# Two-layer transformer trunk: four attention groups, dense FFN, then routed experts

A Trainium2 kernel in raw Bass, and a series of changes to it. Each change is traced through the code, then its result is given.

The kernel takes 256 tokens, in two halves of 128, through two layers: attention in four groups (`ORDER`), then a dense feed-forward of six steps in layer 0 and eight routed experts of seven steps in layer 1. Dense step 1 has 256 hidden columns and every other step has 512. Each engine runs its own program, ordered against the others by counted semaphores. Feed-forward weights arrive by DMA in units of 4,096 columns of `wmem`; the scalar engine writes a rounded high copy (`high`), the vector engine replaces the raw weights by the remainder (`low`), and the tensor engine sums three products per block in PSUM. The fills named in `FILLS` take PSUM banks 6 and 7 in turn, counted by `tr_full` and `tr_free`.

## The inputs

The reference program's inputs, by name, type and shape:

~~~text
x: float32 [1, 256, 1024]
g_mix: float32 [2, 1024]
w_in: float32 [2, 1024, 2820]
b_f: float32 [2, 4]
g_q: float32 [2, 3, 64]
g_k: float32 [2, 3, 64]
swa_sinks: float32 [2, 4]
rel_bias: float32 [2, 4, 257]
g_out: float32 [2, 4, 256]
w_out: float32 [2, 1024, 1024]
g_ffn: float32 [2, 1024]
w_ff_gate: float32 [1, 1024, 2816]
w_ff_up: float32 [1, 1024, 2816]
w_ff_down: float32 [1, 2816, 1024]
w_router: float32 [1, 1024, 8]
w_exp_gate: float32 [1, 8, 1024, 3584]
w_exp_up: float32 [1, 8, 1024, 3584]
w_exp_down: float32 [1, 8, 3584, 1024]
~~~

## The kernel

This version passes the check below. Parts that the changes do not touch are left out, as marked.

~~~python
from contextlib import ExitStack
import numpy as np
import concourse.bass as bass
from concourse import mybir
ALU = mybir.AluOpType
ACT = mybir.ActivationFunctionType
AX = mybir.AxisListType
F32 = mybir.dt.float32
F32R = mybir.dt.float32r
I32 = mybir.dt.int32
ds = bass.ds
P = 128
T = 256
NT = T // P
D = 1024
KD = D // P
L = 2
H = 4
HD = 64
GW = H * HD
EPS = 1e-6
SCALE = HD ** -0.5
NEG = -1e30
FD = 2816
FE = 3584
E = 8
CLIP = 128
RB = 2 * CLIP + 1
EXT = 384
SC = 3 * P
ORDER = ["D", "A", "C", "B"]
COL0 = {"A": 0, "B": 768, "C": 1280, "D": 2048}
COLS = {"A": 768, "B": 512, "C": 768, "D": 772}
CAT = {"A": 0, "B": 1, "C": 2, "D": 3}
QK = {"B": 0, "C": 1, "D": 2}
YB = (6, 4)
UNIT = 4096
WIN = [{}, {}]
# ... lines 39 to 46 left out
HANKEL = [_at, WIN[1]["A"] + KD * COLS["A"]]
SETS = [[(8, 2, 3), (0, 1, 6)], [(4, 5, 0), (2, 3, 6)]]
HIGH = [(4, 5, 7), (1, 8, 7)]
UNITS = {g: [(0, 512, 0), (0, 512, 1)] + ([] if g == "B" else [(512, COLS[g] - 512, 0), (512, COLS[g] - 512, 1)])
         for g in ORDER}
FT = 512
QUARTERS = 4
FILLS = [("x", i) for i in range(4)]
# ... lines 55 to 63 left out
FILL = {name: n for n, name in enumerate(FILLS)}
NFILL = len(FILLS)
assert NFILL % 2 == 0
PUNIT = {}
# ... lines 68 to 70 left out
NPU = len(PUNIT)
NPF = NPU + 2
SUSE = {n: i for i, n in enumerate(["Dsum", "D", "Az", "Aw", "C", "B", "out"])}
NSU = len(SUSE)
C_ID, C_UP, C_NEGLOW = 0, 128, 128 + 257
C_AMASK = C_NEGLOW + 256
C_ANEG, C_CAUSAL, C_BLOCK = C_AMASK + SC, C_AMASK + 2 * SC, C_AMASK + 3 * SC
C_ALIBI = C_AMASK + 4 * SC
C_IOTA = C_ALIBI + H * SC
C_REV = C_IOTA + P
C_ALL = C_REV + E
G_MIX, G_FFN, G_OUT, G_Q, G_K = 0, L * KD, 2 * L * KD, 3 * L * KD, 3 * L * KD + 3 * L
G_ALL = G_K + 3 * L
NORMED = {(g, u): n for n, (g, u) in enumerate((g, u) for g in ORDER if g != "A" for u in range(2))}
SOFT = [g for g in ORDER if g != "A"]
R_DIFF, R_MASK, R_ALL = 14, 15, 25
# ... lines 87 to 106 left out
def trunk(nc, x_in, g_mix, w_in, b_f, g_q, g_k, swa_sinks, rel_bias, g_out, w_out, g_ffn,
          w_ff_gate, w_ff_up, w_ff_down, w_router, w_exp_gate, w_exp_up, w_exp_down, consts, out):
    with ExitStack() as ctx:
        def sb(name, shape, dt=F32):
            return ctx.enter_context(nc.sbuf_tensor(name, shape, dt))
        def sem(name):
            return ctx.enter_context(nc.semaphore(name))
        def sb_both(name, shape):
            with nc.sbuf_tensor(name, shape, F32) as plain:
                pass
            return plain, ctx.enter_context(nc.sbuf_tensor(name + "_rounded", shape, F32R))
        ext = nc.dram_tensor("ext_rel_bias", [L, H, EXT], F32).ap()
        with nc.sbuf_tensor("wmem", [P, 9 * UNIT], F32) as wmem:
# ... lines 120 to 176 left out
        ps = ctx.enter_context(nc.psum_tensor("ps", [P, 8, 512], F32))
# ... lines 178 to 188 left out
        def all_t(a):
            return a.rearrange("p (k t) -> p k t", t=T)
        def slots(a, part):
            return a[:, part * KD * P:(part + 1) * KD * P].rearrange("p (k t) -> p k t", t=P)
# ... lines 193 to 205 left out
        def win(l, g):
            return wmem[:, WIN[l][g]:WIN[l][g] + KD * COLS[g]].rearrange("p (k c) -> p k c", k=KD)
        def unit(u, k=KD, cols=FT):
            return wmem[:, u * UNIT:u * UNIT + k * cols].rearrange("p (k c) -> p k c", k=k)
        wo = wmem[:, 6 * UNIT:8 * UNIT].rearrange("p (k c) -> p k c", k=KD)
# ... lines 211 to 281 left out
        def filled(eng, l, name):
            eng.wait_ge(tr_full, l * NFILL + FILL[name] + 1)
        def emptied(eng, l, name):
            n = FILL[name]
            eng.wait_ge(tr_free[n % 2], l * (NFILL // 2) + n // 2 + 1)
        def bank(name):
            return ps[:, 6 + FILL[name] % 2, :]
        def pbank(m):
            return ps[:, m % 2, :]
        DENSE_STEPS = FD // FT + 1
        EXPERT_STEPS = FE // FT
        assert FD == (DENSE_STEPS - 1) * FT + FT // 2 and DENSE_STEPS % 2 == 0 and EXPERT_STEPS % 2 == 1
        MOE_STEPS = E * EXPERT_STEPS
        def steps(eng, one, n, first, use, parity):
            peeled = n if n == DENSE_STEPS else n - 4
            for s in range(peeled):
                one(s, (parity + s) % 2, first + s, use + (parity + s) // 2, None)
            if peeled == n:
                return
            with eng.Fori(0, 2) as i:
                for s in (peeled, peeled + 1):
                    one(s, (parity + s) % 2, eng.snap(i * 2 + (first + s)), eng.snap(i + (use + (parity + s) // 2)), i)
        def pairs(eng, body):
            with eng.Fori(0, E // 2) as pair:
                for p in range(2):
                    body(pair, p, eng.snap(pair * 2 + p), eng.snap(pair * (2 * EXPERT_STEPS) + (DENSE_STEPS + p * EXPERT_STEPS)),
                         eng.snap(pair * EXPERT_STEPS + (DENSE_STEPS // 2 + p * (EXPERT_STEPS // 2))))
        def by_most(eng, slots_path, tokens_path):
            n = eng.value_load(cmax[0:1, 0:1], min_val=0, max_val=T)
            with eng.If(n < P + 1):
                slots_path()
            with eng.Else():
                tokens_path()
            eng.end_ifs()
        def unless_last(eng, s, n, loop, run):
            if loop is None:
                if s < n - 1:
                    run()
                return
            if s < n - 3:
                run()
                return
            with eng.If(loop < 1):
                run()
            eng.end_ifs()
        def next_expert(eng, pair, p, run):
            if p == 0:
                run()
                return
            with eng.If(pair < E // 2 - 1):
                run()
            eng.end_ifs()
        def hidden_cols(s, dense):
            return FT // 2 if dense and s == 1 else FT
        def weight(u, kind, cols):
            k, c = (KD, cols) if kind < 2 else (cols // P, D)
            return units_r[u][:, 0:k * c].rearrange("p (k c) -> p k c", k=k)
        def quarter_r(u, q, cols):
            n = KD * cols // QUARTERS
            return units_r[u][:, q * n:(q + 1) * n]
        def quarter(u, q, cols):
            n = KD * cols // QUARTERS
            return wmem[:, u * UNIT + q * n:u * UNIT + (q + 1) * n]
        def scale_qk(eng, l, gi, g, t):
            filled(eng, l, (g, "qk", t))
            nb = 3 if g == "B" else 4
            if g == "A":
                sq_, sk_ = SCALE, 1.0
            else:
                n = l * 3 + QK[g]
                sq_, sk_ = gT[:, G_Q + n:G_Q + n + 1], gT[:, G_K + n:G_K + n + 1]
            for b0, b1, s in ((0, 2, sq_), (2, nb, sk_)):
                dst = qkT[:, gi % 2, b0:b1, t * P:(t + 1) * P]
                src = bank((g, "qk", t))[:, b0 * P:b1 * P].rearrange("p (b c) -> p b c", c=P)
                if t == 0:
                    ins = eng.tensor_scalar(dst, src, s, None, ALU.mult)
                else:
                    ins = eng.activation(dst, src, ACT.Copy, scale=s)
            ins.then_inc(tr_free[FILL[g, "qk", t] % 2], 1)
        block = ctx.enter_context(nc.Block())
        @block.sync
        def _(sp):
# ... lines 364 to 366 left out
            def load_w_in_d(l):
                for k0, k1, c0, c1, done in ((0, 4, 0, 2 * GW, s_win["D"]), (4, KD, 0, 2 * GW, s_wd[0]),
                                             (0, KD, 2 * GW, COLS["D"], s_wd[1])):
                    sp.dma_start(win(l, "D")[:, k0:k1, c0:c1],
                                 w_in[l, k0 * P:k1 * P, COL0["D"] + c0:COL0["D"] + c1].rearrange("(k p) c -> p k c", p=P)) \
                        .then_inc(done, 16)
            def load_w_out(l, i):
                sp.dma_start(wo[:, 4 * i:4 * i + 4, :],
                             w_out[l, 512 * i:512 * (i + 1), :].rearrange("(k p) c -> p k c", p=P)).then_inc(s_wo[i], 16)
            def load_up(w, l, i, kind, f0, cols=FT):
                sp.dma_start(unit(SETS[l][i][kind], KD, cols), w[:, ds(f0, cols)].rearrange("(k p) c -> p k c", p=P)) \
                    .then_inc(s_raw[i][kind], 16)
            def load_down(w, l, i, f0, rows=FT):
                sp.dma_start(unit(SETS[l][i][2], rows // P, D), w[ds(f0, rows), :].rearrange("(k p) c -> p k c", p=P)) \
                    .then_inc(s_raw[i][2], 16)
            def extend():
# ... lines 383 to 415 left out
            sp.dma_start(wr[:], w_router[0].rearrange("(k p) e -> p k e", p=P)).then_inc(s_wr, 16)
            def first_steps(l, gate, up, down, second):
                cols = FT
                if l == 0:
                    load_up(gate, 0, 0, 0, 0, cols)
# ... lines 421 to 426 left out
                if l == 0:
                    load_up(up, 0, 0, 1, 0, cols)
                load_down(down, l, 0, 0, cols)
                sp.wait_ge(sc_full, l * NSU + SUSE["out"] + 1)
                load_up(gate, l, 1, 0, cols, second)
                load_up(up, l, 1, 1, cols, second)
                if l == 0:
                    load_down(down, l, 1, cols, second)
            def step(l, i, kinds, weights, f0, step_):
                for kind in kinds:
                    sp.wait_ge((g_full, u_full, d_full)[kind], step_ * 2 - 2)
                    if kind < 2:
                        load_up(weights[kind], l, i, kind, f0)
                    else:
                        load_down(weights[2], l, i, f0)
            dense = (w_ff_gate[0], w_ff_up[0], w_ff_down[0])
            first_steps(0, *dense, FT // 2)
            for s in range(2, DENSE_STEPS):
                step(0, s % 2, (0, 1, 2), dense, s * FT - FT // 2, s)
            for done in (g_full, u_full, d_full):
                sp.wait_ge(done, 2 * (DENSE_STEPS - 1))
            load_w_in_d(1)
            load_w_in(1, "B")
            sp.wait_ge(g_full, 2 * DENSE_STEPS)
            sp.wait_ge(u_full, 2 * DENSE_STEPS)
            load_w_in(1, "A")
            load_table(1)
            load_w_in(1, "C")
            sp.wait_ge(d_full, 2 * DENSE_STEPS)
            load_w_out(1, 0)
            load_w_out(1, 1)
            first_steps(1, w_exp_gate[0, 0], w_exp_up[0, 0], w_exp_down[0, 0], FT)
            for m in range(2, MOE_STEPS + 1):
                for kind, n in ((0, m), (1, m), (2, m - 1)):
                    if n == MOE_STEPS:
                        continue
                    e, s = divmod(n, EXPERT_STEPS)
                    step_ = DENSE_STEPS + n
                    sp.wait_ge((g_full, u_full, d_full)[kind], step_ * 2 - 2)
                    if kind < 2:
                        load_up((w_exp_gate, w_exp_up)[kind][0, e], 1, n % 2, kind, s * FT)
                    else:
                        load_down(w_exp_down[0, e], 1, n % 2, s * FT)
            for t in range(NT):
                sp.wait_ge(x_added, 4 * E + 2 * (t + 1))
# ... lines 472 to 474 left out
        def _(pe):
# ... lines 476 to 619 left out
            def attention(l):
                norm(l, "x")
                for u in range(4):
                    project(l, "D", u)
                project(l, "A", 0)
                forget_sums(l)
                qk_transposes(l, 0, "D")
                scores(l, 0, "D")
                project(l, "A", 1)
                project(l, "A", 2)
                p_transposes(l, "D")
                project(l, "A", 3)
                values(l, 0, "D")
                project(l, "C", 0)
                qk_transposes(l, 1, "A")
                o_transposes(l, 0, "D")
                scores(l, 1, "A")
                project(l, "C", 1)
                project(l, "C", 2)
                stick_sums(l)
                project(l, "C", 3)
                values(l, 1, "A")
                qk_transposes(l, 2, "C")
                scores(l, 2, "C")
                project(l, "B", 0)
                o_transposes(l, 1, "A")
                project(l, "B", 1)
                p_transposes(l, "C")
                values(l, 2, "C")
                out_project(l, 0, ["D", "A"])
                qk_transposes(l, 3, "B")
                o_transposes(l, 2, "C")
                scores(l, 3, "B")
                out_project(l, 0, ["C"])
                out_project(l, 1, ["D"])
                p_transposes(l, "B")
                values(l, 3, "B")
                out_project(l, 1, ["A"])
                o_transposes(l, 3, "B")
                out_project(l, 0, ["B"])
                out_project(l, 1, ["C"])
                norm(l, "y", (0, 1))
                out_project(l, 1, ["B"])
                emptied(pe, l, ("y", 0))
                emptied(pe, l, ("y", 1))
            def second_norm(l):
                norm(l, "y", (2, 3))
            def second_ready(l):
                emptied(pe, l, ("y", 2))
                emptied(pe, l, ("y", 3))
            def gate_up(l, i, step, bufs, src, t, cols, count, kinds=(0, 1)):
                for kind in kinds:
                    full = (g_full, u_full)[kind]
                    hi, lo = weight(HIGH[l][kind], kind, cols), weight(SETS[l][i][kind], kind, cols)
                    o = ps[:, 2 * bufs + kind, 0:cols]
                    for k in range(KD):
                        if t == 0 and k % 2 == 0:
                            pe.wait_ge(lo_ready[kind], step * QUARTERS + (k // 2 + 1))
                        xhk, xlk = src[0][:, k, t * P:(t + 1) * P], src[1][:, k, t * P:(t + 1) * P]
                        pe.matmul(o, xhk, hi[:, k, :], start=(k == 0), stop=False)
                        pe.matmul(o, xhk, lo[:, k, :], start=False, stop=False)
                        mm = pe.matmul(o, xlk, hi[:, k, :], start=False, stop=(k == KD - 1))
                    mm.then_inc(full, count)
            def transposes(bufs, cols, done, count):
                pe.wait_ge(h_ready, done)
                for b in range(cols // P):
                    mm = pe.transpose(ps[:, 2 * bufs, b * P:(b + 1) * P], hid[bufs][:, b * P:(b + 1) * P], ident)
                mm.then_inc(t_full, count)
            def down(l, i, step, bufs, t, cols, done, count, first=False):
                hi, lo = weight(HIGH[l][2], 2, cols), weight(SETS[l][i][2], 2, cols)
                pe.wait_ge(hl_ready, done)
                blocks = cols // P
                for b in range(blocks):
                    hhb, hlb = [a[:, bufs, b * P:(b + 1) * P] for a in (hh_r, hl_r)]
                    for half in range(2):
                        part = b * QUARTERS // blocks + (half if blocks < QUARTERS else 0)
                        if t == 0 and (half == 0 or blocks < QUARTERS):
                            pe.wait_ge(lo_ready[2], step * QUARTERS + (part + 1))
                        o, c = ps[:, YB[t] + half, :], slice(half * 512, (half + 1) * 512)
                        pe.matmul(o, hhb, hi[:, b, c], start=(first and b == 0), stop=False, skip_group_check=True)
                        pe.matmul(o, hhb, lo[:, b, c], start=False, stop=False, skip_group_check=True)
                        mm = pe.matmul(o, hlb, hi[:, b, c], start=False, stop=(b == blocks - 1), skip_group_check=True)
                mm.then_inc(d_full, count)
            def all_tokens(l, n, first_step, use, parity):
                src = (xh_r, hT_r)
                def one(s, i, step, use_, _):
                    cols = hidden_cols(s, l == 0)
                    if l == 0 and s == 0:
                        gate_up(l, i, step, 0, src, 0, cols, 1, (0,))
                        second_norm(l)
                        gate_up(l, i, step, 0, src, 0, cols, 1, (1,))
                        second_ready(l)
                        gate_up(l, i, step, 1, src, 1, cols, 1, (0,))
                        transposes(0, cols, step * 2 + 1, 1)
                        gate_up(l, i, step, 1, src, 1, cols, 1, (1,))
                        down(l, i, step, 0, 0, cols, step * 2 + 1, 1, first=True)
                        transposes(1, cols, step * 2 + 2, 1)
                        return
                    gate_up(l, i, step, 0, src, 0, cols, 1)
                    if s:
                        down(l, 1 - i, step - 1, 1, 1, hidden_cols(s - 1, l == 0), step * 2, 1, first=(s == 1))
                    transposes(0, cols, step * 2 + 1, 1)
                    gate_up(l, i, step, 1, src, 1, cols, 1)
                    down(l, i, step, 0, 0, cols, step * 2 + 1, 1, first=(s == 0))
                    transposes(1, cols, step * 2 + 2, 1)
                steps(pe, one, n, first_step, use, parity)
                down(l, (parity + n - 1) % 2, first_step + (n - 1), 1, 1, FT, first_step * 2 + 2 * n, 1)
            pe.wait_ge(s_id, 16)
            pe.wait_ge(s_gain, 16 * 7)
            pe.transpose(ps[:, 0, 0:G_ALL], grow[:, :], con[0:G_ALL, C_ID:C_ID + G_ALL]).then_inc(gains_T, 1)
            attention(0)
            all_tokens(0, DENSE_STEPS, 0, 0, 0)
            attention(1)
            second_norm(1)
            second_ready(1)
            pe.wait_ge(s_wr, 16)
            for t in range(NT):
                for k in range(KD):
                    mm = pe.matmul(ps[:, 0, t * E:(t + 1) * E], hT[:, k, t * P:(t + 1) * P], wr[:, k, :],
                                   start=(k == 0), stop=(k == KD - 1))
            mm.then_inc(r_pe, 1)
            pe.wait_ge(r_dve, R_MASK)
            pe.matmul(ps[:, 1, 0:E], up[:, 0:P], mask[:, 0, :], start=True, stop=True)
            pe.matmul(ps[:, 1, E:2 * E], up[:, P + 1:2 * P + 1], mask[:, 0, :], start=True, stop=False)
            pe.matmul(ps[:, 1, E:2 * E], up[:, 0:P], mask[:, 1, :], start=False, stop=True)
            pe.matmul(ps[:, 1, 2 * E:3 * E], up[:, P + 1:2 * P + 1], mask[:, 0, :], start=True, stop=False)
            pe.matmul(ps[:, 1, 2 * E:3 * E], up[:, P + 1:2 * P + 1], mask[:, 1, :], start=False, stop=True).then_inc(r_pe, 1)
            pe.wait_ge(r_dve, R_ALL)
            def gather(e):
# ... lines 749 to 760 left out
            def half_up(m, kind):
                e, s = divmod(m, EXPERT_STEPS)
                hi, lo = weight(HIGH[1][kind], kind, FT), weight(SETS[1][m % 2][kind], kind, FT)
                o = ps[:, 2 * (m % 2) + kind, :]
                if kind == 0 and s == 0:
                    pe.wait_ge(gx_dve, e * KD + KD)
                for k in range(KD):
                    if k % 2 == 0:
                        pe.wait_ge(lo_ready[kind], (DENSE_STEPS + m) * QUARTERS + k // 2 + 1)
                    xhk, xlk = xeh_r[e % 2][:, k, :], xel_r[e % 2][:, k, :]
                    pe.matmul(o, xhk, hi[:, k, :], start=(k == 0), stop=False)
# ... lines 772 to 774 left out
            def scatter(e, t):
# ... lines 776 to 780 left out
                for half in range(2):
                    pe.matmul(ps[:, 4 + half, :], back[e % 2][:, t * P:(t + 1) * P], ye[:, half * 512:(half + 1) * 512],
                              start=True, stop=True).then_inc(e_full, 1)
            def slot_down(m):
                e, s = divmod(m, EXPERT_STEPS)
                step = DENSE_STEPS + m
                if s == 0 and e:
                    pe.wait_ge(ye_dve, e)
                    pe.wait_ge(ye_act, e)
                if m == 0:
                    pe.wait_ge(x_added, 4)
                down(1, m % 2, step, m % 2, 0, FT, step * 2 + 2, 2, first=(s == 0))
            def slots_path():
                gather(0)
                back_transposes(0)
                for m in range(MOE_STEPS):
# ... lines 797 to 803 left out
                    if s == 1 and e:
                        scatter(e - 1, 1)
                    transposes(m % 2, FT, (DENSE_STEPS + m) * 2 + 2, 2)
                    if e + 1 < E and s == 4:
                        gather(e + 1)
# ... lines 809 to 821 left out
        def _(act):
# ... lines 823 to 874 left out
            def read_qk(l, gi, g):
                scale_qk(act, l, gi, g, 1)
            def softmax(l, gi, g):
                act.wait_ge(m_ready, 3 * l + SOFT.index(g) + 1)
                for h in range(H):
                    for t in range(NT):
                        c0, c1 = (0, P) if t == 0 else (P, SC)
                        n = t * H + h
                        ins = act.activation(Lbufs[l][:, h, c0:c1], Lbufs[l][:, h, c0:c1], ACT.Exp, bias=nm[:, n:n + 1],
                                             accum_out=rsum[:, n:n + 1])
                    ins.then_inc(p_ready, 1)
                if g == "B":
                    act.wait_ge(mx_part, 2 * (l + 1))
                    act.activation(esink[:], esink[:], ACT.Exp).then_inc(es_ready, 1)
            def stick_softplus(l):
                act.wait_ge(a_relu, l + 1)
                act.activation(Lbufs[l][:], ps[:, 2:2 + H, 0:SC], ACT.Abs).then_inc(sc_free, 1)
                act.wait_ge(sc_free, l * NSU + SUSE["Az"] + 1)
                act.activation(Lbufs[l][:], Lbufs[l][:], ACT.Exp, scale=-1.0).then_inc(a_abs, 1)
                act.wait_ge(a_abs, 2 * l + 1)
                act.activation(Lbufs[l][:], Lbufs[l][:], ACT.Ln, bias=1.0).then_inc(a_abs, 1)
# ... lines 896 to 898 left out
            def read_p(l, g):
                for h in (1, 3):
                    filled(act, l, (g, "p", h))
                    act.activation(pTs[l][:, h, :], bank((g, "p", h))[:, 0:SC], ACT.Copy).then_inc(tr_free[FILL[g, "p", h] % 2], 1)
# ... lines 903 to 911 left out
            def attention(l):
                norm(l, "x")
                for u in range(4):
                    read_unit(l, 0, "D", u)
                forget(l)
                read_unit(l, 1, "A", 0)
                read_qk(l, 0, "D")
                softmax(l, 0, "D")
                read_unit(l, 1, "A", 1)
                read_unit(l, 1, "A", 2)
                read_p(l, "D")
                read_unit(l, 1, "A", 3)
                read_unit(l, 2, "C", 0)
                read_qk(l, 1, "A")
                read_oT(l, "D")
                stick_softplus(l)
                read_unit(l, 2, "C", 1)
                read_unit(l, 2, "C", 2)
                stick_exp(l, 1)
                read_unit(l, 2, "C", 3)
                read_qk(l, 2, "C")
                softmax(l, 2, "C")
                read_unit(l, 3, "B", 0)
                read_oT(l, "A")
                read_unit(l, 3, "B", 1)
                read_p(l, "C")
                first_high(l)
                read_qk(l, 3, "B")
                read_oT(l, "C")
                softmax(l, 3, "B")
                read_p(l, "B")
                read_oT(l, "B")
                norm(l, "y")
            def high(l, i, kind, step, use, cols=FT, first=False):
                act.wait_ge(s_raw[i][kind], (use + 1) * 16)
                if not first:
                    act.wait_ge((g_full, u_full, d_full)[kind], step * 2)
                for q in range(QUARTERS):
                    act.activation(quarter_r(HIGH[l][kind], q, cols), quarter(SETS[l][i][kind], q, cols),
                                   ACT.Copy).then_inc(hi_ready[kind], 1)
            def first_high(l):
                act.wait_ge(pr_full, l * NPF + PUNIT["B", 1] + 1)
                act.wait_ge(s_tabm, l + 1)
                for kind in range(2 - l):
                    high(l, 0, kind, l * DENSE_STEPS, l * (DENSE_STEPS // 2), hidden_cols(0, l == 0), first=True)
            def silu(bufs, done, count, cols):
                act.wait_ge(g_full, done)
                act.activation(hid[bufs][:, 0:cols], ps[:, 2 * bufs, 0:cols], ACT.Silu).then_inc(silu_ready, count)
            def hidden_high(bufs, done, count, cols):
                act.wait_ge(t_full, done)
                act.activation(hh_r[:, bufs, 0:cols], ps[:, 2 * bufs, 0:cols], ACT.Copy).then_inc(hh_ready, count)
            def all_tokens(l, n, first_step, use, parity):
                def one(s, i, step, use_, loop):
                    cols = hidden_cols(s, l == 0)
                    silu(0, step * 2 + 1, 1, cols)
                    high(l, i, 2, step, use_, cols, first=(s == 0 and l == 0))
                    hidden_high(0, step * 2 + 1, 1, cols)
                    after = hidden_cols(s + 1, l == 0)
                    unless_last(act, s, n, loop, lambda: high(l, 1 - i, 0, step + 1, use_ + i, after))
                    silu(1, step * 2 + 2, 1, cols)
                    unless_last(act, s, n, loop, lambda: high(l, 1 - i, 1, step + 1, use_ + i, after))
                    hidden_high(1, step * 2 + 2, 1, cols)
                steps(act, one, n, first_step, use, parity)
            attention(0)
            all_tokens(0, DENSE_STEPS, 0, 0, 0)
            attention(1)
            act.wait_ge(r_dve, R_DIFF)
            act.activation(em[:], dm[:], ACT.Exp).then_inc(r_act, 1)
            act.wait_ge(r_dve, R_ALL)
            def gather_high(e):
                for k in range(KD):
                    if k % 4 == 0:
                        act.wait_ge(gx_full, e * 3 + (k // 4 + 1))
# ... lines 985 to 990 left out
            def read_out(e):
                act.wait_ge(d_full, (DENSE_STEPS + (e + 1) * EXPERT_STEPS) * 2)
                if e:
                    act.wait_ge(e_full, e * 4)
                act.activation(ye[:, 512:1024], ps[:, 7, :], ACT.Copy).then_inc(ye_act, 1)
            def slots_path():
                high(1, 0, 1, DENSE_STEPS, DENSE_STEPS // 2)
                gather_high(0)
                read_back(0)
                for m in range(MOE_STEPS):
                    e, s = divmod(m, EXPERT_STEPS)
                    i, step = m % 2, DENSE_STEPS + m
                    silu(i, step * 2 + 2, 2, FT)
                    if m + 1 < MOE_STEPS:
                        for kind in range(2):
                            high(1, 1 - i, kind, step + 1, (step + 1) // 2)
                    if s == 0 and e:
                        read_out(e - 1)
                    hidden_high(i, step * 2 + 2, 2, FT)
                    high(1, i, 2, step, step // 2)
                    if e + 1 < E and s == 4:
                        gather_high(e + 1)
# ... lines 1013 to 1015 left out
            def tokens_path():
                act.activation(xh_r, hT[:], ACT.Copy).then_inc(all_high, 1)
                def expert(pair, p, e, first_step, use):
                    high(1, p, 1, first_step, use)
                    all_tokens(1, EXPERT_STEPS, first_step, use, p)
                    next_expert(act, pair, p,
                                lambda: high(1, 1 - p, 0, first_step + EXPERT_STEPS, use + (EXPERT_STEPS + p) // 2))
                pairs(act, expert)
            by_most(act, slots_path, tokens_path)
# ... lines 1025 to 1064 left out
                                keys = c1 - c0
                                backward = bass.AP(tensor=hankels[l].tensor, offset=hankels[l].offset + h * T + keys - 1,
                                                   ap=[list(hankels[l].ap[0]), [-1, keys]])
                                ins = pool.tensor_tensor(tabCs[l][:, h, c0:c1], backward,
                                                         con[:, C_BLOCK + c0:C_BLOCK + c1], ALU.add)
                        ins.then_inc(s_tabm, 1)
                norm(l, "y")
        @block.vector
        def _(dve):
            def norm_scale(l, name, t):
                dve.wait_ge(rx_ready, NT * (2 * l + (name == "y")) + t + 1)
                dve.tensor_scalar(xs[:, t, :], x[:, t, :], rx[:, t:t + 1], None, ALU.mult).then_inc(xs_ready, 1)
            def norm_read(l, name, ts=range(NT)):
                c0 = (G_FFN if name == "y" else G_MIX) + l * KD
                if name == "y" and l == 0:
                    for i in [2 * t + half for t in ts for half in range(2)]:
                        t = i // 2
                        dve.wait_ge(xh_ready, i + 1)
                        for b in range(4):
                            k = 4 * (i % 2) + b
                            ins = dve.scalar_tensor_tensor(
                                out=hT_r[:, k, t * P:(t + 1) * P], in0=bank((name, i))[:, b * P:(b + 1) * P],
                                scalar=gT[:, c0 + k:c0 + k + 1], in1=xh_r[:, k, t * P:(t + 1) * P],
                                op0=ALU.mult, op1=ALU.subtract)
                        ins.then_inc(tr_free[i % 2], 1)
                    return
                for i in [2 * t for t in ts]:
                    t = i // 2
                    filled(dve, l, (name, i))
                    dve.tensor_tensor(hT[:, 0:4, t * P:(t + 1) * P], bank((name, i)).rearrange("p (b c) -> p b c", c=P),
                                      spread(gT[:, c0:c0 + 4], 4, P), ALU.mult).then_inc(tr_free[0], 1)
            def spread(ap, n, width):
                return ap.unsqueeze(2).broadcast_to([P, n, width])
            def read_unit(l, gi, g, u):
                if u >= 2:
                    return
                m = PUNIT[g, u]
                dve.wait_ge(pr_full, l * NPF + m + 1)
                if g == "A":
                    filled(dve, l, (ORDER[gi - 1], "qk", u))
                    dve.tensor_copy(stage[:, u, :], pbank(m)[:, :]).then_inc(pr_free[m % 2], 1)
                    return
                n = NORMED[g, u] + l * len(NORMED)
                k = 6 if g == "B" else 8
# ... lines 1109 to 1114 left out
                if g == "B":
                    for half in range(2):
                        src = pbank(m)[:, half * P:(half + 1) * P].rearrange("p (b c) -> p b c", c=HD)
                        dst = stage[:, u, 0:2 * P].rearrange("p (b a c) -> p b a c", b=2, a=2)[:, :, half, :]
                        dve.tensor_tensor(dst, src, spread(rq[:, u, 2 * half:2 * half + 2], 2, HD), ALU.mult)
                    dve.tensor_tensor(stage[:, u, 2 * P:3 * P].rearrange("p (h c) -> p h c", c=HD),
                                      pbank(m)[:, 2 * P:3 * P].rearrange("p (h c) -> p h c", c=HD),
# ... lines 1122 to 1179 left out
            def read_p(l, g):
                for h in (0, 2):
                    filled(dve, l, (g, "p", h))
                    dve.tensor_copy(pTs[l][:, h, :], bank((g, "p", h))[:, 0:SC]).then_inc(tr_free[FILL[g, "p", h] % 2], 1)
            def inverse(l, g):
                n = 3 * l + SOFT.index(g)
                dve.wait_ge(p_ready, 4 * (4 * l + ORDER.index(g)) + H)
                if g == "B":
                    dve.wait_ge(es_ready, l + 1)
                    dve.tensor_tensor(rsum[:], rsum[:], esink[:], ALU.add).then_inc(rs_part, 1)
                    dve.wait_ge(rs_part, l + 1)
                dve.reciprocal(rinv[:], rsum[:]).then_inc(ri_ready, 1)
                dve.wait_ge(ri_ready, n + 1)
            def group_out(l, gi, g, meanwhile=None):
                filled(dve, l, (g, "o"))
                if gi:
                    filled(dve, l, (ORDER[gi - 1], "oT"))
                o = obuf[:].rearrange("p a (h c) -> p (a h) c", c=HD)
                b = FILL[g, "o"] % 2
                src = bank((g, "o"))[:, :].rearrange("p (n c) -> p n c", c=HD)
                if g == "A":
                    dve.tensor_copy(o, src).then_inc(tr_free[b], 1)
                else:
                    dve.tensor_tensor(o, src, spread(rinv[:], 8, HD), ALU.mult).then_inc(tr_free[b], 1)
                emptied(dve, l, (g, "o"))
                for t in range(NT):
                    dve.tensor_tensor_reduce(out=osq[:, t, :], in0=obuf[:, t, :], in1=obuf[:, t, :], scale=1.0, scalar=0.0,
                                             op0=ALU.mult, op1=ALU.add, accum_out=sso[:, t:t + 1]).then_inc(sso_ready, 1)
                if meanwhile:
                    meanwhile()
                dve.wait_ge(ro_ready, 4 * l + gi + 1)
                for t in range(NT):
                    ins = dve.tensor_scalar(obuf[:, t, :], obuf[:, t, :], ro[:, t:t + 1], None, ALU.mult)
                ins.then_inc(o_ready, 1)
            def add_out(l, t):
                if t:
                    dve.wait_ge(sc_full, (l + 1) * NSU)
                for half in range(2):
                    if not t:
                        dve.wait_ge(pr_full, l * NPF + NPU + half + 1)
                    xt = x[:, t, half * 512:(half + 1) * 512]
                    ins = dve.tensor_tensor(xt, ps[:, 2 * t + half, :], xt, ALU.add)
                    if not t:
                        ins.then_inc(pr_free[half], 1)
                if t:
                    ins.then_inc(sc_free, 1)
            def attention(l):
                norm_read(l, "x")
                read_unit(l, 0, "D", 0)
                read_unit(l, 0, "D", 1)
                forget(l)
                table_d(l)
                scale_qk(dve, l, 0, "D", 0)
                softmax(l, 0, "D")
                read_unit(l, 1, "A", 0)
                read_unit(l, 1, "A", 1)
                read_p(l, "D")
                inverse(l, "D")
                group_out(l, 0, "D")
                scale_qk(dve, l, 1, "A", 0)
                stick_relu(l)
                read_unit(l, 2, "C", 0)
                stick_softplus(l)
                read_unit(l, 2, "C", 1)
                stick_logits(l, 1)
                group_out(l, 1, "A", meanwhile=lambda: scale_qk(dve, l, 2, "C", 0))
                softmax(l, 2, "C")
                read_unit(l, 3, "B", 0)
                read_p(l, "C")
                inverse(l, "C")
                read_unit(l, 3, "B", 1)
                group_out(l, 2, "C")
                scale_qk(dve, l, 3, "B", 0)
                softmax(l, 3, "B")
                low(l, 0, 0, l * DENSE_STEPS)
                read_p(l, "B")
                inverse(l, "B")
                group_out(l, 3, "B")
                if l == 0:
                    low(0, 0, 1, 0)
                for t in range(NT):
                    add_out(l, t)
                    norm_scale(l, "y", t)
                    norm_read(l, "y", (t,))
            def stick_softplus(l):
                m = con[:, C_AMASK:C_AMASK + SC].unsqueeze(1).broadcast_to([P, H, SC])
                dve.wait_ge(a_abs, 2 * (l + 1))
                dve.tensor_tensor(L2s[l], L2s[l], Lbufs[l], ALU.add).then_inc(a_sp, 1)
                dve.wait_ge(a_sp, 2 * l + 1)
                dve.tensor_tensor(L2s[l], L2s[l], m, ALU.mult).then_inc(a_sp, 1)
            def stick_logits(l, gi):
                m = con[:, C_ANEG:C_ANEG + SC].unsqueeze(1).broadcast_to([P, H, SC])
                dve.wait_ge(sc_full, l * NSU + SUSE["Aw"] + 1)
                dve.tensor_tensor(Lbufs[l], ps[:, 2:2 + H, 0:SC], m, ALU.add).then_inc(sc_free, 1)
                dve.wait_ge(sc_free, l * NSU + SUSE["Aw"] + 1)
            def low(l, i, kind, step, cols=FT):
                for q in range(QUARTERS):
                    dve.wait_ge(hi_ready[kind], step * QUARTERS + (q + 1))
                    u = SETS[l][i][kind]
                    dve.tensor_tensor(quarter_r(u, q, cols), quarter(u, q, cols),
                                      quarter_r(HIGH[l][kind], q, cols), ALU.subtract).then_inc(lo_ready[kind], 1)
            def hidden(bufs, done, count, cols):
                dve.wait_ge(silu_ready, done)
                dve.wait_ge(u_full, done)
                dve.tensor_tensor(hid[bufs][:, 0:cols], ps[:, 2 * bufs + 1, 0:cols], hid[bufs][:, 0:cols], ALU.mult) \
                    .then_inc(h_ready, count)
            def hidden_low(bufs, done, count, cols):
                dve.wait_ge(hh_ready, done)
                dve.tensor_tensor(hl_r[:, bufs, 0:cols], ps[:, 2 * bufs, 0:cols], hh_r[:, bufs, 0:cols],
                                  ALU.subtract).then_inc(hl_ready, count)
            def all_tokens(l, n, first_step, use, parity):
                def one(s, i, step, use_, loop):
                    cols = hidden_cols(s, l == 0)
                    hidden(0, step * 2 + 1, 1, cols)
                    low(l, i, 2, step, cols)
                    hidden_low(0, step * 2 + 1, 1, cols)
                    after = hidden_cols(s + 1, l == 0)
                    unless_last(dve, s, n, loop, lambda: low(l, 1 - i, 0, step + 1, after))
                    hidden(1, step * 2 + 2, 1, cols)
                    unless_last(dve, s, n, loop, lambda: low(l, 1 - i, 1, step + 1, after))
                    hidden_low(1, step * 2 + 2, 1, cols)
                steps(dve, one, n, first_step, use, parity)
            def router():
                rev = con[:, C_REV:C_REV + E].unsqueeze(1).broadcast_to([P, NT, E])
                count = [0]
                def done(ins):
                    count[0] += 1
                    ins.then_inc(r_dve, 1)
                    dve.wait_ge(r_dve, count[0])
                def first_largest(values, top, onehot):
                    done(dve.tensor_reduce(top[:], values[:], AX.X, ALU.max))
                    done(dve.tensor_tensor(tmp[:], values[:], spread(top[:], NT, E), ALU.is_equal))
# ... lines 1312 to 1345 left out
            attention(0)
            all_tokens(0, DENSE_STEPS, 0, 0, 0)
            for t in range(NT):
                dve.wait_ge(d_full, 2 * DENSE_STEPS - 1 + t)
                for half in range(2):
                    xt = x[:, t, half * 512:(half + 1) * 512]
# ... lines 1352 to 1372 left out
            def read_out(e):
                dve.wait_ge(d_full, (DENSE_STEPS + (e + 1) * EXPERT_STEPS) * 2)
                if e:
                    dve.wait_ge(e_full, e * 4)
# ... lines 1377 to 1424 left out
_INS = ["x", "g_mix", "w_in", "b_f", "g_q", "g_k", "swa_sinks", "rel_bias", "g_out", "w_out", "g_ffn",
        "w_ff_gate", "w_ff_up", "w_ff_down", "w_router", "w_exp_gate", "w_exp_up", "w_exp_down"]
_OUTS = [((1, 256, 1024), "float32")]
def kernel(**inputs):
# ... lines 1429 to 1436 left out
    for name, value in given.items():
        a = _np.ascontiguousarray(value)
        arrays[f"in_{name}_dram"] = a
        args.append(nc.dram_tensor(f"in_{name}_dram", a.shape, _mybir.dt.from_np(a.dtype), kind="ExternalInput").ap())
    for i, (shape, dtype) in enumerate(_OUTS):
        dt = _mybir.dt.from_np(_np.dtype(dtype))
        args.append(nc.dram_tensor(f"out_{i}_dram", shape, dt, kind="ExternalOutput").ap())
# ... lines 1444 to 1448 left out
~~~

## The check

Each version is built for the chip and then run in the instruction-level simulator with its race detector on. The run must end, and the outputs must be finite and agree with the reference within bounds. A version can fail by a data race (a PSUM bank conflict among them), a semaphore race, a deadlock, NaN or inf, wrong values, a read of memory that it has not written, or a refusal by the build. The simulator fills memory that was never written with NaN and refuses most reads of bytes that still belong to an earlier tile.

## Change 1, to the kernel above

~~~diff
--- before.py
+++ after.py
@@ -293,11 +293,9 @@
         assert FD == (DENSE_STEPS - 1) * FT + FT // 2 and DENSE_STEPS % 2 == 0 and EXPERT_STEPS % 2 == 1
         MOE_STEPS = E * EXPERT_STEPS
         def steps(eng, one, n, first, use, parity):
-            peeled = n if n == DENSE_STEPS else n - 4
+            peeled = n - 4
             for s in range(peeled):
                 one(s, (parity + s) % 2, first + s, use + (parity + s) // 2, None)
-            if peeled == n:
-                return
             with eng.Fori(0, 2) as i:
                 for s in (peeled, peeled + 1):
                     one(s, (parity + s) % 2, eng.snap(i * 2 + (first + s)), eng.snap(i + (use + (parity + s) // 2)), i)
@@ -1251,12 +1249,11 @@
                 group_out(l, 2, "C")
                 scale_qk(dve, l, 3, "B", 0)
                 softmax(l, 3, "B")
-                low(l, 0, 0, l * DENSE_STEPS)
+                for kind in range(2 - l):
+                    low(l, 0, kind, l * DENSE_STEPS, hidden_cols(0, l == 0))
                 read_p(l, "B")
                 inverse(l, "B")
                 group_out(l, 3, "B")
-                if l == 0:
-                    low(0, 0, 1, 0)
                 for t in range(NT):
                     add_out(l, t)
                     norm_scale(l, "y", t)
~~~

The change makes `steps` put the last four dense steps in a two-iteration `Fori`, and moves the DVE's layer-0 `low` for kind 1 ahead of `read_p(l, "B")`. Two things are to be checked: whether the widths each `one` body fixes when traced hold in both iterations, and whether `hi_ready[1]` can reach the count `low` awaits before the DVE's later work.

`peeled = n - 4` is 2 for the six dense steps. One traced body with `s` = 2 serves steps 2 and 4, and one with `s` = 3 serves steps 3 and 5. `step` and `use_` are register values, but `hidden_cols` gets the Python `s`. The tensor engine's `down(l, 1 - i, step - 1, 1, 1, hidden_cols(s - 1, l == 0), step * 2, 1, first=(s == 1))` therefore fixes 256 columns in the body for `s` = 2. On trip 0 it handles step 1, which is 256 wide. On trip 1 it handles step 3, which is 512 wide: `blocks` is 2 instead of 4, and hidden columns 256 to 511 never enter `ps[:, YB[t] + half, :]` for `t` = 1. `d_full` is still incremented, so nothing stalls.

The scalar engine's `first_high` gives `hi_ready[1]` its four increments ahead of `softmax(l, 3, "B")`, which the vector engine's `inverse(l, "B")` needs. The moved `low` asks for 1 to 4 and gets them.

Tokens 128 to 255 lose rows 1,536 to 1,791 of `w_ff_down`, so the values are wrong.

Verdict: it gives wrong values.

Result: the version gave wrong values.

~~~text
output 0 (1, 256, 1024): relative error 1.323e-01 (under 2e-2 is asked for); farthest at (0, 192, 529): 0.8014470338821411 for -1.1962652206420898
~~~

## Change 2, to the kernel above

~~~diff
--- before.py
+++ after.py
@@ -704,17 +704,6 @@
                 src = (xh_r, hT_r)
                 def one(s, i, step, use_, _):
                     cols = hidden_cols(s, l == 0)
-                    if l == 0 and s == 0:
-                        gate_up(l, i, step, 0, src, 0, cols, 1, (0,))
-                        second_norm(l)
-                        gate_up(l, i, step, 0, src, 0, cols, 1, (1,))
-                        second_ready(l)
-                        gate_up(l, i, step, 1, src, 1, cols, 1, (0,))
-                        transposes(0, cols, step * 2 + 1, 1)
-                        gate_up(l, i, step, 1, src, 1, cols, 1, (1,))
-                        down(l, i, step, 0, 0, cols, step * 2 + 1, 1, first=True)
-                        transposes(1, cols, step * 2 + 2, 1)
-                        return
                     gate_up(l, i, step, 0, src, 0, cols, 1)
                     if s:
                         down(l, 1 - i, step - 1, 1, 1, hidden_cols(s - 1, l == 0), step * 2, 1, first=(s == 1))
@@ -730,8 +719,6 @@
             attention(0)
             all_tokens(0, DENSE_STEPS, 0, 0, 0)
             attention(1)
-            second_norm(1)
-            second_ready(1)
             pe.wait_ge(s_wr, 16)
             for t in range(NT):
                 for k in range(KD):
~~~

The change removes the tensor engine's special first dense step in layer 0 and its calls to `second_norm(1)` and `second_ready(1)`. Two things are to be checked: whether the tensor engine still issues every `("y", 2)` and `("y", 3)` fill that other engines await in both layers, and whether the second token half of `xh_r` and `hT` is written before `gate_up` and the router matmuls read it.

The tensor engine's `attention` issues `norm(l, "y", (0, 1))`. Fills `("y", 2)` and `("y", 3)` come from `second_norm`, and both of its calls are deleted, so neither layer issues them. In layer 0 the vector engine ends `attention(0)` with `norm_read(l, "y", (t,))` for `t` = 1, which waits for `xh_ready` at 3 before reading `bank((name, i))` for `i` = 2. No other wait in that branch guards the bank, so the count stands for the fill, and it stays at 2.

The tensor engine passes `emptied` for fills 0 and 1, runs `gate_up` on the first half, and in `transposes(0, cols, step * 2 + 1, 1)` waits for `h_ready` at 1. That increment comes from `hidden` in the vector engine's `all_tokens`, behind the blocked `norm_read`. Each engine waits for the other: a deadlock.

`second_ready` also held the tensor engine until the second halves of `xh_r` and `hT` were written. The `gate_up` for `t` = 1 still comes behind the `h_ready` wait, but the router matmuls have no wait in its place, a second fault that the deadlock hides.

Verdict: it deadlocks.

Result: the version deadlocked.

~~~text
DeadlockException: Deadlock detected!
simulate(): machine quiescent with 70 timeline(s) still parked — deadlock:
  core 0 I-1007: parked on DeviceAcquire { device: Engine { engine: PE, component: WAIT_STAGE }, role: OTHER, parts: DeviceParts { mask: 65535, mode: 0 } }
  core 0 I-1007: parked on SemWait { wait: SyncWait { sync_type: semaphore, id: 168, ant_name: Some("ffn_hidden_ready"), wait_mode: sem_ge_imm, wait_value: Some(1), wait_reg: None }, receive_overhead_ns: 29 }
  core 0 I-1008: parked on DeviceAcquire { device: Engine { engine: PE, component: WAIT_STAGE }, role: OTHER, parts: DeviceParts { mask: 65535, mode: 0 } }
  core 0 I-1009: parked on DeviceAcquire { device: Engine { engine: PE, component: WAIT_STAGE }, role: OTHER, parts: DeviceParts { mask: 65535, mode: 0 } }
[cut]
~~~

## Change 3, to the kernel above

~~~diff
--- before.py
+++ after.py
@@ -1251,12 +1251,11 @@
                 group_out(l, 2, "C")
                 scale_qk(dve, l, 3, "B", 0)
                 softmax(l, 3, "B")
-                low(l, 0, 0, l * DENSE_STEPS)
+                for kind in range(2 - l):
+                    low(l, 0, kind, l * DENSE_STEPS, hidden_cols(0, l == 0))
                 read_p(l, "B")
                 inverse(l, "B")
                 group_out(l, 3, "B")
-                if l == 0:
-                    low(0, 0, 1, 0)
                 for t in range(NT):
                     add_out(l, t)
                     norm_scale(l, "y", t)
~~~

The change moves the vector engine's layer-0 `low` for kind 1 from after `group_out(l, 3, "B")` to before `read_p(l, "B")`, in one loop with kind 0. Two things are to be checked: whether `hi_ready[1]` reaches its count without needing anything the vector engine does later, and whether the `cols` now passed give both layers the same quarters as before.

On the scalar engine `first_high(l)` loops `for kind in range(2 - l)`, so in layer 0 it makes four increments of `hi_ready[0]` and then four of `hi_ready[1]`. It stands before `read_qk(l, 3, "B")` and `softmax(l, 3, "B")` on a queue that the Trainium skill's TensorE page calls strict FIFO. The moved `low` waits for `hi_ready[1]` at 1 to 4, and has passed ahead of `read_p(l, "B")`, `inverse(l, "B")` and `group_out(l, 3, "B")`. `read_p` copies the transposed results of that softmax, `inverse` waits for `p_ready` at 16, four of them from it, and `group_out` follows. All three end only after the increments, so none feeds them, and the earlier wait closes no circle.

`hidden_cols(0, l == 0)` is 512 in both layers, since only `s == 1` is halved. That is the default `FT`, so a quarter keeps 8 * 512 / 4 = 1,024 columns. Layer 0 takes kinds 0 and 1 at step 0, layer 1 kind 0 at step 6. `low` rewrites unit 2 in place, each quarter behind its `high`.

Verdict: it passes the check.

Result: the version passed the check.

## Change 4, on top of change 3

This one passes the check and is taken as given; a later change starts from it.

~~~diff
--- before.py
+++ after.py
@@ -966,10 +966,9 @@
                     silu(0, step * 2 + 1, 1, cols)
                     high(l, i, 2, step, use_, cols, first=(s == 0 and l == 0))
                     hidden_high(0, step * 2 + 1, 1, cols)
-                    after = hidden_cols(s + 1, l == 0)
-                    unless_last(act, s, n, loop, lambda: high(l, 1 - i, 0, step + 1, use_ + i, after))
+                    unless_last(act, s, n, loop, lambda: high(l, 1 - i, 0, step + 1, use_ + i))
                     silu(1, step * 2 + 2, 1, cols)
-                    unless_last(act, s, n, loop, lambda: high(l, 1 - i, 1, step + 1, use_ + i, after))
+                    unless_last(act, s, n, loop, lambda: high(l, 1 - i, 1, step + 1, use_ + i))
                     hidden_high(1, step * 2 + 2, 1, cols)
                 steps(act, one, n, first_step, use, parity)
             attention(0)
~~~

## Change 5, on top of change 3

~~~diff
--- before.py
+++ after.py
@@ -441,8 +441,10 @@
                         load_down(weights[2], l, i, f0)
             dense = (w_ff_gate[0], w_ff_up[0], w_ff_down[0])
             first_steps(0, *dense, FT // 2)
-            for s in range(2, DENSE_STEPS):
-                step(0, s % 2, (0, 1, 2), dense, s * FT - FT // 2, s)
+            with sp.Fori(1, DENSE_STEPS // 2) as i:
+                f0 = i * (2 * FT) - FT // 2
+                step(0, 0, (0, 1, 2), dense, f0, sp.snap(i * 2))
+                step(0, 1, (0, 1, 2), dense, f0 + FT, sp.snap(i * 2 + 1))
             for done in (g_full, u_full, d_full):
                 sp.wait_ge(done, 2 * (DENSE_STEPS - 1))
             load_w_in_d(1)
~~~

The change replaces the sync engine's unrolled weight loads for dense steps 2 to 5 with a two-iteration `Fori` that loads two steps per pass. Two things are to be checked: whether `f0` and `f0 + FT` select the same weight slices as the unrolled offsets, and whether the snapped step numbers make the `g_full`, `u_full` and `d_full` waits protect the buffers each load overwrites.

The unrolled offsets `s * FT - FT // 2` are 768, 1,280, 1,792 and 2,304 for steps 2 to 5. In the loop `i` is 1 and 2, so `f0` is 768 and 1,792, and `f0 + FT` is 1,280 and 2,304. The last slice ends at 2,816, which is `FD`. Even steps keep set 0 and odd steps set 1, with the kinds in the same order, so the slices and their units are unchanged.

`sp.snap(i * 2)` gives 2 and 4, and `sp.snap(i * 2 + 1)` gives 3 and 5. `step` waits for `step_ * 2 - 2`, that is 2, 4, 6 and 8 in turn. Every dense step adds two to each of `g_full`, `u_full` and `d_full`, one per token half, and the Trainium skill's TensorE page has matmuls complete in program order. For step s the count thus means that step s - 2, the previous user of the same set, has been read. Those matmuls had waited for all four `lo_ready` quarters, each behind its `hi_ready`, so `high` and `low` were finished with the units too. Each load lands in an idle unit.

Verdict: it passes the check.

Result: the version passed the check.

## Change 6, on top of change 4

~~~diff
--- before.py
+++ after.py
@@ -1073,10 +1073,10 @@
             def norm_scale(l, name, t):
                 dve.wait_ge(rx_ready, NT * (2 * l + (name == "y")) + t + 1)
                 dve.tensor_scalar(xs[:, t, :], x[:, t, :], rx[:, t:t + 1], None, ALU.mult).then_inc(xs_ready, 1)
-            def norm_read(l, name, ts=range(NT)):
+            def norm_read(l, name):
                 c0 = (G_FFN if name == "y" else G_MIX) + l * KD
                 if name == "y" and l == 0:
-                    for i in [2 * t + half for t in ts for half in range(2)]:
+                    for i in range(4):
                         t = i // 2
                         dve.wait_ge(xh_ready, i + 1)
                         for b in range(4):
@@ -1087,7 +1087,7 @@
                                 op0=ALU.mult, op1=ALU.subtract)
                         ins.then_inc(tr_free[i % 2], 1)
                     return
-                for i in [2 * t for t in ts]:
+                for i in (0, 2):
                     t = i // 2
                     filled(dve, l, (name, i))
                     dve.tensor_tensor(hT[:, 0:4, t * P:(t + 1) * P], bank((name, i)).rearrange("p (b c) -> p b c", c=P),
@@ -1258,7 +1258,7 @@
                 for t in range(NT):
                     add_out(l, t)
                     norm_scale(l, "y", t)
-                    norm_read(l, "y", (t,))
+                norm_read(l, "y")
             def stick_softplus(l):
                 m = con[:, C_AMASK:C_AMASK + SC].unsqueeze(1).broadcast_to([P, H, SC])
                 dve.wait_ge(a_abs, 2 * (l + 1))
@@ -1291,10 +1291,9 @@
                     hidden(0, step * 2 + 1, 1, cols)
                     low(l, i, 2, step, cols)
                     hidden_low(0, step * 2 + 1, 1, cols)
-                    after = hidden_cols(s + 1, l == 0)
-                    unless_last(dve, s, n, loop, lambda: low(l, 1 - i, 0, step + 1, after))
+                    unless_last(dve, s, n, loop, lambda: low(l, 1 - i, 0, step + 1))
                     hidden(1, step * 2 + 2, 1, cols)
-                    unless_last(dve, s, n, loop, lambda: low(l, 1 - i, 1, step + 1, after))
+                    unless_last(dve, s, n, loop, lambda: low(l, 1 - i, 1, step + 1))
                     hidden_low(1, step * 2 + 2, 1, cols)
                 steps(dve, one, n, first_step, use, parity)
             def router():
~~~

The change runs the vector engine's `norm_read(l, "y")` once after both token halves are added and scaled, and makes `low` use `FT` columns for the next step's gate and up weights. Two things are to be checked: whether `add_out(l, 1)` can get its `sc_full` count while fills `("y", 0)` and `("y", 1)` remain unread, and whether the wider `low` touches only written, unshared bytes.

`add_out(l, 1)` waits for `sc_full` at `(l + 1) * NSU`, the "out" use, and reads `ps[:, 2 * t + half, :]`, banks 2 and 3. On the tensor engine `norm(l, "y", (0, 1))` is followed by `out_project(l, 1, ["B"])`, and only then by `emptied(pe, l, ("y", 0))`. Fills 0 and 1 sit in banks 6 and 7, one each, and `norm_scale(l, "y", 0)`, which feeds them, stays ahead of `add_out(l, 1)`. The last projection therefore runs before either bank need be freed, and the count arrives. `norm_read` then frees both banks in layer 0 and bank 6 in layer 1. In layer 0 the tensor engine's first `gate_up` takes weights whose `low` stands ahead of `read_p(l, "B")`, so it reaches `second_norm`.

`low` changes only after dense step 0, where `after` was 256: its quarters grow from 512 to 1,024 columns. In the version it starts from, `high` already uses `FT` there, reading all of units 0 and 1 and writing all of units 4 and 5. `low` waits for `hi_ready` at 5 to 8, quarter by quarter, so it reads only bytes that `high` has handled. `high` itself waits there for `g_full` at 2, by when the tensor engine has read the last attention weights of layer 0. The refill of units 0 and 1 for step 3 waits for `g_full` and `u_full` at 4, behind `lo_ready` at 8.

Verdict: it passes the check.

Result: the version passed the check.
